# A change to a kernel

A Trainium2 kernel in Tile. Each change is traced through the code before it is run; then its result is given, and at the end why.

## The inputs

From the reference program:

~~~python
D_MODEL = 1024
BATCH = 1
SEQ = 1024
DEPTH = 2
SC_GROUPS = 8
SC_WIDTH = 512
SC_WIDTH_CONV = 3
CF_GROUPS = 8
CF_WIDTH = 512
CF_WIDTH_CONV = 31
EV_IN = 3 * SC_WIDTH + 2 * CF_WIDTH
EV_OUT_IN = SC_WIDTH + CF_WIDTH
LRU_HEADS = 8
LRU_WIDTH = 512
LRU_BLOCK = LRU_WIDTH // LRU_HEADS
LRU_CONV = 4
LRU_C = 8.0
DIL_PATTERNS = ((128, 1), (512, 4), (2048, 16))
N_DIL_GROUPS = len(DIL_PATTERNS)
DIL_HEADS = 4
DIL_HEAD_DIM = 64
DIL_OUT = DIL_HEADS * DIL_HEAD_DIM
DIL_QKV = N_DIL_GROUPS * DIL_OUT
ATTN_BLOCK = 128
OD_IN = 2 * LRU_WIDTH + 3 * DIL_QKV
OD_OUT_IN = LRU_WIDTH + DIL_OUT
D_FF = 2816
FFN_CONV = 3
N_EVEN = (DEPTH + 1) // 2
N_ODD = DEPTH // 2
EPS = 1e-6
kernel_name = "hybrid_conv_lru_dilated_trunk"
_drawn_inputs = setup_inputs
def setup_inputs(seed: int = 0) -> dict:
    key = jax.random.key(seed)
    ks = iter(jax.random.split(key, 40))
    f32 = jnp.float32
    def nrm(shape, fan_in):
        return jax.random.normal(next(ks), shape, f32) * (fan_in ** -0.5)
    def gain(shape):
        return 1.0 + 0.05 * jax.random.normal(next(ks), shape, f32)
    def bias(shape):
        return 0.01 * jax.random.normal(next(ks), shape, f32)
    u = jax.random.uniform(next(ks), (N_ODD, LRU_WIDTH), f32, minval=0.9, maxval=0.999)
    a0 = u ** (1.0 / LRU_C)
    lam = jnp.log(a0) - jnp.log1p(-a0)
    return {
        "x": jax.random.normal(next(ks), (BATCH, SEQ, D_MODEL), f32),
        "mix_norm_g": gain((DEPTH, D_MODEL)),
        "ffn_norm_g": gain((DEPTH, D_MODEL)),
        "ev_w_in": nrm((N_EVEN, D_MODEL, EV_IN), D_MODEL),
        "ev_sc_conv_w": nrm((N_EVEN, SC_WIDTH_CONV, SC_WIDTH), SC_WIDTH_CONV),
        "ev_cf_conv_w": nrm((N_EVEN, CF_WIDTH_CONV, CF_WIDTH), CF_WIDTH_CONV),
        "ev_cf_conv_b": bias((N_EVEN, CF_WIDTH)),
        "ev_cf_ln_g": gain((N_EVEN, CF_WIDTH)),
        "ev_cf_ln_b": bias((N_EVEN, CF_WIDTH)),
        "ev_w_out": nrm((N_EVEN, EV_OUT_IN, D_MODEL), EV_OUT_IN),
        "od_w_in": nrm((N_ODD, D_MODEL, OD_IN), D_MODEL),
        "od_lru_conv_w": nrm((N_ODD, LRU_CONV, LRU_WIDTH), LRU_CONV),
        "od_lru_conv_b": bias((N_ODD, LRU_WIDTH)),
        "od_lru_wa": nrm((N_ODD, LRU_HEADS, LRU_BLOCK, LRU_BLOCK), LRU_BLOCK),
        "od_lru_ba": bias((N_ODD, LRU_WIDTH)),
        "od_lru_wx": nrm((N_ODD, LRU_HEADS, LRU_BLOCK, LRU_BLOCK), LRU_BLOCK),
        "od_lru_bx": bias((N_ODD, LRU_WIDTH)),
        "od_lru_lam": lam,
        "od_q_norm_g": gain((N_ODD, DIL_HEAD_DIM)),
        "od_k_norm_g": gain((N_ODD, DIL_HEAD_DIM)),
        "od_w_out": nrm((N_ODD, OD_OUT_IN, D_MODEL), OD_OUT_IN),
        "ffn_w_gate": nrm((DEPTH, D_MODEL, D_FF), D_MODEL),
        "ffn_w_up": nrm((DEPTH, D_MODEL, D_FF), D_MODEL),
        "ffn_conv_w": nrm((DEPTH, FFN_CONV, D_FF), FFN_CONV),
        "ffn_conv_b": bias((DEPTH, D_FF)),
        "ffn_w_down": nrm((DEPTH, D_FF, D_MODEL), D_FF),
    }
def setup_inputs(seed=0):
    import zlib
    import numpy as np
    out = dict(_drawn_inputs(seed))
    spreads = {}
    factors = {'ev_cf_conv_b': 4.472,
     'ev_cf_ln_b': 8.0,
     'od_lru_conv_b': 2.811,
     'od_lru_ba': 64.0,
     'od_lru_bx': 55.104,
     'od_q_norm_g': 8.0,
     'od_k_norm_g': 8.0,
     'ffn_conv_b': 8.0}
    for name, (base, spread) in spreads.items():
        noise = np.random.default_rng([zlib.crc32(name.encode()), seed]).standard_normal(out[name].shape)
        drawn = base * np.exp(spread * noise) if base else spread * noise
        out[name] = __import__('jax').numpy.asarray(drawn.astype(out[name].dtype))
    for name, factor in factors.items():
        out[name] = (out[name] * factor).astype(out[name].dtype)
    return out
~~~

## The kernel

This version passes the check below. Parts that the changes do not touch are left out, as marked.

~~~python
import math
from contextlib import ExitStack
import numpy as np
import concourse.bass as bass
import concourse.tile as tile
from concourse import mybir
from concourse._compat import with_exitstack
F32 = mybir.dt.float32
F32R = mybir.dt.float32r
AF = mybir.ActivationFunctionType
ALU = mybir.AluOpType
AX = mybir.AxisListType
# ... lines 13 to 16 left out
KD = D // P
EPS = 1e-6
NEG = -1.0e30
DFF = 2816
NF = DFF // P
# ... lines 22 to 35 left out
U_F = (28, 28 + 66 + 26 + 6)
# ... lines 37 to 39 left out
NU = U_F[1] + 66
@with_exitstack
def trunk(ctx, tc, x, wpk, par, wgate, masks, ident, out):
    nc = tc.nc
    cpool = ctx.enter_context(tc.tile_pool(name="cpool", bufs=1))
    hpool = ctx.enter_context(tc.tile_pool(name="hpool", bufs=8))
    xpool = ctx.enter_context(tc.tile_pool(name="xpool", bufs=1))
    npool = ctx.enter_context(tc.tile_pool(name="npool", bufs=1))
    wpool = ctx.enter_context(tc.tile_pool(name="wpool", bufs=4))
    rpool = ctx.enter_context(tc.tile_pool(name="rpool", bufs=2))
    dpool = ctx.enter_context(tc.tile_pool(name="dpool", bufs=1, space=bass.MemoryType.DRAM))
# ... lines 51 to 56 left out
    def g_tile(dt=F32):
        return E["g"].tile([P, 1024], dt, tag="g", name=nm("g"))
    def x_tile(slot, a=4, b=512):
        return xpool.tile([P, a, b], F32, tag=f"x{slot}", name=nm("x"))
    class X:
# ... lines 62 to 68 left out
    def e_tile(dt=F32):
        return E["e"].tile([P, 1024], dt, tag="e", name=nm("e"))
    def mm_tile():
        return E["mm"].tile([P, 1024], F32, tag="mm", name=nm("mm"))
    def tr_tile(shape):
        return E["tr"](shape)
    def open_g(st):
        E["g"] = st.enter_context(tc.tile_pool(name=nm("gp"), bufs=8, reuse_waits="tile"))
    def open_e(st):
        E["e"] = st.enter_context(tc.tile_pool(name=nm("ep"), bufs=7, reuse_waits="tile"))
        E["t"] = lambda: e_tile()[:, 0:512]
    def t_tile():
        return E["t"]()
    def open_side(st):
        for key, bufs in (("hy", 2), ("r2", 2), ("tp", 2)):
            E[key] = st.enter_context(tc.tile_pool(name=nm(key + "p"), bufs=bufs, side="right", reuse_waits="tile"))
        E["t"] = lambda: E["tp"].tile([P, 512], F32, tag="tp", name=nm("tp"))
    def open_gate(st):
        for key, bufs in (("s", 6), ("ts", 4)):
            E[key] = st.enter_context(tc.tile_pool(name=nm(key + "p"), bufs=bufs, side="left", reuse_waits="tile"))
        open_tr(st, 2)
    def open_down(st):
        E["rd"] = st.enter_context(tc.tile_pool(name=nm("rdp"), bufs=8, side="left", reuse_waits="tile"))
        E["ud"] = st.enter_context(
            tc.tile_pool(name=nm("udp"), bufs=2, space=bass.MemoryType.PSUM, reuse_waits="tile"))
# ... lines 94 to 97 left out
        return wpool.tile([P, 4, 512], F32R, tag="w", name=nm("w"))
    def u_tile():
        return E["u"].tile([P, 512], F32, tag="u", name=nm("u"))
    def open_psum(st, mm_bufs, tr_bufs):
        E["mm"] = st.enter_context(
            tc.tile_pool(name=nm("mmp"), bufs=mm_bufs, space=bass.MemoryType.PSUM, reuse_waits="tile"))
        open_tr(st, tr_bufs)
    def open_tr(st, tr_bufs):
        trp = st.enter_context(
            tc.tile_pool(name=nm("trp"), bufs=tr_bufs, space=bass.MemoryType.PSUM, reuse_waits="tile"))
# ... lines 108 to 114 left out
    stw, ste = ExitStack(), ExitStack()
    stp = ExitStack()
    open_g(stw)
    open_e(ste)
    open_psum(stp, 3, 2)
    raws = {}
    def raw_tile():
        return rpool.tile([P, 1024], F32, tag="raw", name=nm("raw"))
    def fetch(u):
        raw = raw_tile()
# ... lines 125 to 130 left out
    def split(raw, alloc, parts=(slice(0, 1024),)):
# ... lines 132 to 137 left out
        raw = raws.pop(u) if u in raws else fetch(u)
        return split(raw, alloc, cuts) if u == U_EVIN else split(raw, alloc)
    xs = [X(2 * hf) for hf in range(2)]
# ... lines 141 to 161 left out
    xscr = [dpool.tile([2, P, KD, 512], F32, name=f"xscr{i}") for i in range(3)]
    fscr = [dpool.tile([NF // 2, 7, P, 512], F32, name=f"fscr{i}") for i in range(2)]
# ... lines 164 to 172 left out
    def mm(o, l, r, st, sp):
        nc.tensor.matmul(o, lhsT=l, rhs=r, start=st, stop=sp)
    def colvec(sm, nt, scale):
# ... lines 176 to 178 left out
        rs = cpool.tile([P, nt], F32, tag=f"rs{nt}", bufs=4, name=nm("rs"))
# ... lines 180 to 225 left out
    class Fast(Norm):
# ... lines 227 to 229 left out
        def tiles(self, name):
            if name not in self.op:
                a = {"T1": hy_tile, "T2": hw_tile, "T3": hw_tile}.get(name, h_tile)
# ... lines 233 to 239 left out
        def put1(self):
# ... lines 241 to 247 left out
            yield
# ... lines 249 to 252 left out
            yield
# ... lines 254 to 256 left out
            yield
# ... lines 258 to 261 left out
            yield
            for k in range(4):
                t4 = x0(4 + k)
                nc.vector.scalar_tensor_tensor(t4, t4, self.gain(4 + k), x1(k), ALU.mult, ALU.subtract)
                self.split("T4", k, t4)
            yield
# ... lines 268 to 288 left out
    def in_first(units, norm, hooks):
        pss, ws = [], []
        for hf in range(2):
            for i, u in enumerate(units):
# ... lines 293 to 295 left out
                in_part(pss[i], ws[i], norm.hT, hf, lambda k: hooks.get((hf, i, k), lambda: None)())
# ... lines 297 to 321 left out
    def r_tile():
        return g_tile(F32R)
    def spill(xs, n):
        def f(hf, c):
            nc.sync.dma_start(xscr[n][hf, :, c, :], xs[hf].c(c))
        return f
    def early_gate(layer, f, alloc=None):
        raw = fetch(U_F[layer] + 2 * f)
        return (raw,) + split(raw, alloc)
    class Weights:
        def __init__(self, u, early=None):
            self.made = {}
            if early is None:
                gate = fetch(u)
            else:
                gate, hi, lo = early
                for name, c in (("A11", slice(0, 512)), ("A12", slice(512, 1024))):
                    self.made[name] = (hi[:, c], lo[:, c])
            up = E["r2"].tile([P, 1024], F32, tag="r2", name=nm("r2"))
            nc.sync.dma_start(up, wpk[u + 1])
            self.s = {"A11": gate[:, 0:512], "A12": gate[:, 512:1024],
                      "A21": up[:, 0:512], "A22": up[:, 512:1024]}
        SUMS = {"S1": ("A21", "A22", ALU.add), "S2": ("S1", "A11", ALU.subtract),
                "S4": ("A12", "S2", ALU.subtract), "S3": ("A21", "A11", ALU.subtract)}
        def get(self, name):
            if name not in self.s:
                a, b, op = self.SUMS[name]
                self.s[name] = E["ts"].tile([P, 512], F32, tag="ts", name=nm("ts"))
                nc.vector.tensor_tensor(self.s[name], self.s[a], self.s[b], op)
            if name in self.made:
                return self.made.pop(name)
            w = E["s"].tile([P, 2, 512], F32R, tag="s", name=nm("s"))
            nc.scalar.copy(w[:, 0, :], self.s[name])
            nc.vector.tensor_sub(w[:, 1, :], self.s[name], w[:, 0, :].bitcast(F32))
            return w[:, 0, :], w[:, 1, :]
    def product(bank, w, b, first):
        (wh, wl), (bh, bl) = w, b
        for k in range(4):
            c = slice(k * P, (k + 1) * P)
            for j, (l, r) in enumerate(((wh[:, c], bh), (wh[:, c], bl), (wl[:, c], bh))):
                nc.tensor.matmul(bank, lhsT=l, rhs=r[:, k, :], start=first and k + j == 0,
                                 stop=k == 3 and j == 2, skip_group_check=True)
    def gate_up(layer, f, norm, w, slots):
        w, op = w or Weights(U_F[layer] + 2 * f), norm.op
        X, Y, Z = u_tile(), u_tile(), u_tile()
        lo, hi = slice(0, 512), slice(512, 1024)
        v, late = {}, []
        def evac(fn):
            late.append(fn) if f < 2 else fn()
        def flush():
            while late:
                late.pop(0)()
        def first():
            wa = x_tile(slots[0])
            v["g"], v["s5"], v["s1"] = wa[:, 0:2, :].rearrange("p a b -> p (a b)"), wa[:, 2, :], wa[:, 3, :]
            nc.scalar.copy(v["s1"], X)
        def gate():
            wb = x_tile(slots[1])
            v["t"], v["d"] = wb[:, 0:2, :].rearrange("p a b -> p (a b)"), wb[:, 2, :]
            g, t = v["g"], v["t"]
            nc.vector.tensor_mul(g, g, norm.br)
            nc.scalar.activation(t, g, AF.Identity, bias=pc(f"fb{layer}", f), scale=pc(f"fw{layer}", 44 + f))
            conv_rest(t, g, lambda i: pc(f"fw{layer}", 22 * i + f), 3)
            nc.scalar.activation(t, t, AF.Silu)
            nc.vector.tensor_mul(t, t, norm.br)
        product(X, w.get("A11"), op["B11"], True)
        evac(first)
        yield
        product(Y, w.get("A12"), op["B21"], True)
        evac(lambda: nc.vector.tensor_add(v["g"][:, lo], v["s1"], Y))
        yield
        product(Z, w.get("S1"), op["T1"], True)
        evac(lambda: nc.scalar.copy(v["s5"], Z))
        yield
        flush()
        s6 = v["s1"]
        product(X, w.get("S2"), op["T2"], False)
        nc.scalar.copy(s6, X)
        yield
        product(Z, w.get("S4"), op["B22"], False)
        nc.vector.tensor_add(v["g"][:, hi], s6, Z)
        if f >= 2:
            gate()
        yield
        s5 = v["s5"]
# ... lines 407 to 416 stand in the diff
            nc.vector.scalar_tensor_tensor(a[:, lo], X, -1.0, t[:, lo], ALU.mult, ALU.mult)
            nc.vector.tensor_add(d, a[:, lo], a[:, hi])
            nc.sync.dma_start(fs[0], a[:, hi])
            nc.sync.dma_start(fs[5], a[:, lo])
            for i in (2, 3, 4):
                nc.sync.dma_start(fs[i], d)
        else:
            nc.vector.tensor_mul(a[:, lo], t[:, lo], X)
            nc.vector.tensor_sub(d, a[:, lo], a[:, hi])
            nc.sync.dma_start(fs[1], a[:, hi])
            nc.sync.dma_start(fs[6], a[:, lo])
            nc.gpsimd.dma_start(fs[3], a[:, lo], accum_op=ALU.add)
            nc.gpsimd.dma_start(fs[5], a[:, lo], accum_op=ALU.add)
            nc.gpsimd.dma_start(fs[4], d, accum_op=ALU.add)
        yield
    def down(layer, xin, make, between):
        NK = NF // 2
        steps = [(l, k) for l in range(4) for k in range(NK)]
        kp, raw, ops = {}, {}, {}
        hk = {}
        def keep(k):
            if k not in kp:
                if k < 2:
                    hk[k] = h_tile().bitcast(F32)
                    kp[k] = hk[k][:, 0:2, :]
                else:
                    q = -(k // 2)
                    if q not in hk:
                        hk[q] = h_tile().bitcast(F32)
                    kp[k] = hk[q][:, 2 * (k % 2):2 * (k % 2) + 2, :]
            return kp[k]
        def load(i):
            l, k = steps[i]
            u = U_F[layer] + 44 + 2 * k
            fs = fscr[layer][k]
            def rd():
                return E["rd"].tile([P, 2, 512], F32, tag="rd", name=nm("rd"))
            def rr():
                return rpool.tile([P, 2, 512], F32, tag="raw", name=nm("raw"))
            def acts(j):
                b = hk[i][:, 2:4, :] if i < 2 else rr() if i < 4 else rd()
                nc.sync.dma_start(b, fs[j:j + 2].rearrange("s p c -> p s c"))
                return b
            if l == 0:
                w = keep(k)
                nc.sync.dma_start(w, wpk[u:u + 2, :, 0:512].rearrange("u p c -> p u c"))
                raw[i] = (w, acts(0))
            elif l == 1:
                w = rd()
                nc.sync.dma_start(w, wpk[u:u + 2, :, 512:1024].rearrange("u p c -> p u c"))
                raw[i] = (w, acts(2))
            elif l == 2:
                w = rd()
                nc.sync.dma_start(w[:, 0, :], wpk[u, :, 512:1024])
                raw[i] = (w, acts(5))
            else:
                w = rd()
                nc.sync.dma_start(w[:, 0, :], wpk[u + 1, :, 512:1024])
                nc.sync.dma_start(w[:, 1, :], fs[4])
                raw[i] = (w,)
        def operands(i):
            l, k = steps[i]
            r, kt = list(raw.pop(i)), kp[k]
            if l == 1:
                w = r[0]
                nc.vector.tensor_add(w[:, 0, :], w[:, 0, :], w[:, 1, :])
                nc.vector.tensor_sub(w[:, 1, :], w[:, 0, :], kt[:, 0, :])
                nc.vector.tensor_sub(kt[:, 1, :], w[:, 1, :], kt[:, 1, :])
            elif l == 2:
                nc.vector.tensor_sub(kt[:, 0, :], kt[:, 0, :], r[0][:, 0, :])
                r[0] = kt
            al = h_tile if i == 0 else hy_tile if i % 3 == 1 else hw_tile
            hi, lo = al(), al()
            for j, src in enumerate(r):
                c = slice(2 * j, 2 * j + 2)
                nc.scalar.copy(hi[:, c, :], src)
                nc.vector.tensor_sub(lo[:, c, :], src, hi[:, c, :].bitcast(F32))
            ops[i] = (hi, lo)
        LA, LO = 4, 2
        load(0)
        load(1)
        yield
        operands(0)
        for i in range(2, LA):
            load(i)
        yield
        xs, done = [X(2 * hf) for hf in range(2)], None
        for hf, h in ((1, 0), (0, 0), (0, 1), (1, 1)):
            for c in (4 * h, 4 * h + 2):
                nc.sync.dma_start(xs[hf].c(c, 2), xin[hf, :, c:c + 2, :])
        M = 4
        bx = [E["tr"]([P, 512]) if m < 2 else u_tile() for m in range(M)]
        bz = [u_tile() for _ in range(M)]
        def times(bank, o, w, b, first):
            hi, lo = o
            for m in range(M):
                c = slice(m * P, (m + 1) * P)
                for j, (l, r) in enumerate(((hi, hi), (hi, lo), (lo, hi))):
                    nc.tensor.matmul(bank[m], lhsT=l[:, w, c], rhs=r[:, b, :], start=first and j == 0,
                                     stop=j == 2, skip_group_check=True)
        def to_x(hf, c, bank, op=ALU.add):
            v = xs[hf].c(c)
            nc.vector.tensor_tensor(v, v, bank, op)
        operands(1)
        for i, (l, k) in enumerate(steps):
            if i + LA < len(steps):
                load(i + LA)
            if i + LO < len(steps):
# ... lines 525 to 531 stand in the diff
                px, pz = (lambda: times(bx, o, l % 2, 2 + l % 2, i == 0),
                          lambda: times(bz, o, 1 - l % 2, 3 - l % 2, k == 0 and l < 2))
                for f in (pz, px) if (l, k) == (2, NK - 1) else (px, pz):
                    f()
            if k < NK - 1:
                continue
            if l == 0:
                for m in range(M):
                    to_x(1, m, bx[m])
                for m in range(M):
                    to_x(1, m, bz[m])
            elif l == 1:
                for m in range(M):
                    to_x(0, m, bx[m])
                for m in range(M):
                    to_x(0, 4 + m, bz[m], ALU.subtract)
            elif l == 2:
# ... lines 549 to 558 stand in the diff
                for m in range(M):
                    done(1, m)
                for m in range(M):
# ... lines 562 to 573 stand in the diff
        (l0, h0), (l1, h1) = norm.xs[0].slots, norm.xs[1].slots
# ... lines 575 to 589 stand in the diff
                d = down(layer, xin, make, between)
                next(d)
            elif n == len(order) - 3:
                next(d)
        st2.close()
        st3 = ExitStack()
        open_down(st3)
        next(d)
        st3.close()
        st.close()
    def mixer0(xs, norm, hooks):
        hT = norm.hT
        us, taps, ptaps = [], [], []
        NPT = 9
        def cf_evac(j, pa, pg):
            sg, t = e_tile(), g_tile()
            nc.vector.tensor_mul(sg, norm.br, pg)
            nc.scalar.activation(sg, sg, AF.Sigmoid)
            nc.vector.tensor_mul(sg, sg, norm.br)
            nc.vector.tensor_mul(t, sg, pa)
            u = e_tile()
            nc.scalar.activation(u, t, AF.Identity, bias=pc("cfb", j), scale=pc("cfw", 4 * 30 + j))
            us.append(u)
            def dve(s):
                return lambda: nc.vector.scalar_tensor_tensor(
                    u[:, s:], t[:, :S - s], pc("cfw", 4 * (30 - s) + j), u[:, s:], ALU.mult, ALU.add)
            box = {}
            def pool(s):
                def f():
                    w = pc("cfw", 4 * (30 - s) + j)
                    if s == 1:
                        box["a"] = g_tile()
                        nc.vector.memset(box["a"][:, 0:1], 0.0)
                        nc.scalar.activation(box["a"][:, 1:], t[:, :S - 1], AF.Identity, scale=w)
                    else:
                        tmp = e_tile()
                        nc.scalar.activation(tmp[:, s:], t[:, :S - s], AF.Identity, scale=w)
                        nc.gpsimd.dma_start(box["a"][:, s:], tmp[:, s:], accum_op=ALU.add)
                return f
            ptaps.extend(pool(s) for s in range(1, NPT + 1))
            taps.extend(dve(s) for s in range(NPT + 1, 31))
            taps.append(lambda: nc.vector.tensor_add(u, u, box["a"]))
        def run(n, m):
            for _ in range(min(m, len(ptaps))):
                ptaps.pop(0)()
            for _ in range(min(n, len(taps))):
                taps.pop(0)()
        cf = [U_EVIN + i for i in range(8)]
        pa0, pg0, pa1 = in_first(cf[:3], norm, hooks)
        cf_evac(0, pa0, pg0)
        run(6, 3)
        pg1 = in_unit(cf[3], hT)
        cf_evac(1, pa1, pg1)
        run(6, 3)
        for j in (2, 3):
            pa = in_unit(cf[2 * j], hT)
            run(6, 3)
            pg = in_unit(cf[2 * j + 1], hT)
            cf_evac(j, pa, pg)
            run(6, 3)
        ysc = []
        for j in range(4):
            u = U_EVIN + 8 + 3 * j
            pcv = in_unit(u, hT)
            c = e_tile()
            nc.vector.tensor_mul(c, norm.br, pcv)
            nc.vector.tensor_mul(c, c, norm.br)
# ... lines 657 to 663 stand in the diff
            run(6, 3)
            pb = in_unit(u + 2, hT)
            nc.vector.tensor_mul(t, t, pb)
            ysc.append(split(t, r_tile))
            run(6, 3)
        run(1000, 1000)
        parts = [(ysc[k], load_w(U_EVOUT + k)) for k in range(4)]
        def out_sc(i):
            out_pair(xs, i // 4, i % 4, parts)
        def colsum(on, sm):
            ps = mm_tile()
            for hf in range(2):
                s = slice(hf * 512, (hf + 1) * 512)
                mm(ps[:, s], on, sm[:, s], True, True)
            return ps
        sm = e_tile()
        nc.gpsimd.tensor_add(sm, us[0], us[1])
        nc.gpsimd.tensor_add(sm, sm, us[2])
        nc.vector.tensor_add(sm, sm, us[3])
        out_sc(0)
        pm = colsum(one1, sm)
        sq = e_tile()
        for j in range(4):
            nc.vector.scalar_tensor_tensor(us[j], pm, -1.0 / 512.0, us[j], ALU.mult, ALU.add)
        for j in range(4):
            if j == 0:
                nc.scalar.activation(sq, us[j], AF.Square)
            else:
                s2 = e_tile()
                nc.scalar.activation(s2, us[j], AF.Square)
                nc.gpsimd.tensor_add(sq, sq, s2)
        for T in (1, 2, 3):
            out_sc(T)
        rs = colvec(sq, 8, 1.0 / 512.0)
        dg = e_tile()
        diag(dg, rs, 8)
        for T in (4, 5):
            out_sc(T)
        pr = colsum(one1, dg)
        vh, vl = rows4(), rows4()
        ycf = []
        for j in range(4):
            nc.vector.tensor_mul(us[j], us[j], pr)
            nc.scalar.activation(us[j], us[j], AF.Silu, bias=pc("lnb", j), scale=pc("lng", j))
            nc.scalar.copy(vh[j], us[j])
            nc.vector.tensor_sub(vl[j], us[j], vh[j].bitcast(F32))
            ycf.append((vh[j], vl[j]))
        for T in (6, 7):
            out_sc(T)
        return [(ycf[k], load_w(U_EVOUT + 4 + k)) for k in range(4)]
    def lru(norm):
        hT = norm.hT
        lam = parm[:, _C["lam"]:_C["lam"] + 4]
        sp = cpool.tile([P, 4], F32, name="sp")
        ab = cpool.tile([P, 4], F32, name="ab")
        z = cpool.tile([P, 4], F32, name="zz")
        z2 = cpool.tile([P, 4], F32, name="z2")
        nc.vector.scalar_tensor_tensor(ab, lam, -1.0, lam, ALU.mult, ALU.min)
# ... lines 722 to 733 left out
        nc.vector.tensor_scalar(sp, sp, 4.0, None, ALU.mult)
        graw = raw_tile()
        nc.sync.dma_start(graw, wgate)
        gh, gl = split(graw, lambda: e_tile(F32R))
        xca, ra = ([t[:, j, :] for t in (x_tile(i, 2, 1024), x_tile(i + 1, 2, 1024)) for j in range(2)] for i in (0, 2))
        def conv(j, px):
            xc = xca[j]
            xb = e_tile()
            nc.vector.tensor_mul(xb, norm.br, px)
            nc.scalar.activation(xc, xb, AF.Identity, bias=pc("lrb", j), scale=pc("lrw", 12 + j))
            conv_rest(xc, xb, lambda i: pc("lrw", 4 * i + j), 4)
            return xc, split(xc, lambda: e_tile(F32R))
        def gates(j, xc, xp):
            xh, xl = xp
            gts = []
            for gi, bn in ((0, "ba"), (1, "bx")):
                c = slice((4 * gi + j) * P, (4 * gi + j + 1) * P)
                gt = g_tile() if gi else ra[j]
                for hf in range(2):
                    s = slice(hf * 512, (hf + 1) * 512)
                    ps = tr_tile([P, 512])
                    mm(ps, gh[:, c], xh[:, s], True, False)
                    mm(ps, gh[:, c], xl[:, s], False, False)
                    mm(ps, gl[:, c], xh[:, s], False, True)
                    nc.scalar.activation(gt[:, s], ps, AF.Sigmoid, bias=pc(bn, j))
                gts.append(gt)
            r, ix = gts
            nc.gpsimd.tensor_mul(ix, ix, xc)
            nc.scalar.activation(r, r, AF.Tanh, scale=sp[:, j:j + 1])
            return r, ix, xc
        def recip(r, ix, rc):
            for q in range(4):
                s = slice(q * 256, (q + 1) * 256)
                nc.vector.tensor_scalar(rc[:, s], r[:, s], 1.0, None, ALU.add)
                nc.vector.reciprocal(rc[:, s], rc[:, s])
        def scan(r, ix, rc):
            nc.scalar.activation(r, r, AF.Sqrt)
            nc.vector.scalar_tensor_tensor(r, r, 2.0, rc, ALU.mult, ALU.mult)
            nc.gpsimd.tensor_mul(ix, ix, r)
            nc.vector.tensor_scalar(rc, rc, 2.0, -1.0, ALU.mult, ALU.add)
            nc.vector.tensor_tensor_scan(r, rc, ix, 0.0, ALU.mult, ALU.add)
            return r
        pxs = in_first([U_LRU + j for j in range(3)], norm,
                       {(1, 0, 4): lambda: norm.prep(1), (1, 1, 2): lambda: norm.spread(1)})
        cv = [conv(j, pxs[j]) for j in range(3)]
        cv.append(conv(3, in_unit(U_LRU + 3, hT)))
        conv_end = last_lo[0].ins
        ys, sts = [], []
        for j in range(4):
            sts.append(gates(j, *cv[j]))
            pg = in_unit(U_LRU + 4 + j, hT)
            y = g_tile()
            nc.vector.tensor_mul(y, norm.br, pg)
            nc.scalar.activation(y, y, AF.Gelu_apprx_tanh)
            ys.append(y)
        for j in range(4):
            with tc.issue_after(conv_end):
                recip(*sts[j])
        for j in range(4):
# ... lines 793 to 801 stand in the diff
        def small(shape, tag, bufs=4, dt=F32):
            return sp_.tile(shape, dt, tag=tag, bufs=bufs, name=nm(tag))
        def pt_tile(shape):
            return pT_.tile(shape, F32, tag="pt", name=nm("pt"))
        def project(g, which, consume):
            u = U_QKV + 6 * g + 2 * which
            ws = [load_w(u), load_w(u + 1)]
            later = defer.pop() if defer else None
            for tt in range(4):
                ps = pM.tile([P, 2, 256], F32, tag="pm", name=nm("pq"))
                for q in range(2):
                    T = 2 * tt + q
                    h = hT[T // 4]
                    o = (T % 4) * P
                    for k in range(KD):
                        wh, wl = ws[k // 4]
                        c = slice((k % 4) * 256, (k % 4 + 1) * 256)
                        hi, lo = h.hi(k)[:, o:o + P], h.lo(k)[:, o:o + P]
                        mm(ps[:, q, :], hi, wh[:, c], k == 0, False)
                        mm(ps[:, q, :], hi, wl[:, c], False, False)
                        mm(ps[:, q, :], lo, wh[:, c], False, k == KD - 1)
                    if q == 1:
                        if later:
                            later()
                        later = consume(tt, ps)
                    yield
            if later:
                defer.append(later)
        defer = []
        def undefer():
            while defer:
                defer.pop(0)()
        def rstd(T):
            return norm1.rs[T // 4][:, T % 4:T % 4 + 1]
        def scaled(tt, dv, ps):
            for q in range(2):
                nc.scalar.activation(dv[:, q, :], ps[:, q, :], AF.Identity, scale=rstd(2 * tt + q))
        def qk_proj(g, which, dst):
            d = DIL[g][1]
            gcol = qgs if which == 0 else pc("kg")
            def consume(tt, ps):
                hv = ps.rearrange("p a b -> p (a b)").rearrange("p (a b) -> p a b", b=DH)
                qn = small([P, 8, DH], "k2", 3)
                ss = small([P, 8], "ss")
                for q in range(2):
                    nc.scalar.activation(qn[:, 4 * q:4 * q + 4, :], hv[:, 4 * q:4 * q + 4, :], AF.Square,
                                         scale=rstd(2 * tt + q))
                nc.vector.tensor_reduce(ss, qn, AX.X, ALU.add)
                nc.gpsimd.tensor_scalar(ss, ss, 1.0 / DH, EPS, ALU.mult, ALU.add)
                nc.gpsimd.tensor_tensor(ss, ss, nhalf, ALU.pow)
                for q in range(2):
                    nc.vector.tensor_scalar(ss[:, 4 * q:4 * q + 4], ss[:, 4 * q:4 * q + 4], rstd(2 * tt + q),
                                            None, ALU.mult)
                nc.vector.tensor_mul(qn, hv, ss.unsqueeze(2).broadcast_to([P, 8, DH]))
                def turn():
                    qf = qn.rearrange("p a b -> p (a b)")
                    tp = pt_tile([P, 2, 2, P])
                    for pr in range(2):
                        for q in range(2):
# ... lines 861 to 868 left out
            yield from project(g, which, consume)
        def v_proj(g, dst):
# ... lines 871 to 880 left out
            yield from project(g, 2, consume)
# ... lines 882 to 894 left out
        def qkv(g, box):
            box["v"] = [g_tile(), g_tile()]
            box["k"], box["q"] = ([t[:, 0, :], t[:, 1, :]] for t in (x_tile(g % 2 * 2, 2, 1024), x_tile(g % 2 * 2 + 1, 2, 1024)))
            yield from v_proj(g, box["v"])
            yield from qk_proj(g, 1, box["k"])
            yield from qk_proj(g, 0, box["q"])
# ... lines 901 to 906 left out
        def attend(g, box, bi, consume):
# ... lines 908 to 910 left out
            def scores():
# ... lines 912 to 922 left out
                elif g == 2:
# ... lines 924 to 1000 left out
        def reload(hf, after):
            xs[hf] = X(2 - 2 * hf)
            for i, t in enumerate(xs[hf].t):
                nc.vector.tensor_copy(t[:, 0:4:2, 0:1].rearrange("p a b -> p (a b)"), after[:, 2 * i:2 * i + 2])
            for c in range(0, KD, 2):
                nc.sync.dma_start(xs[hf].c(c, 2), xscr[1][hf, :, c:c + 2, :])
        yh, yl = rows4(), rows4()
        for j in range(4):
            nc.scalar.copy(yh[j], ys[j])
            nc.vector.tensor_sub(yl[j], ys[j], yh[j].bitcast(F32))
# ... lines 1011 to 1016 left out
        at = {}
        def combine(bi, res):
# ... lines 1019 to 1029 left out
            nc.vector.tensor_reduce(M, z.rearrange("p g h -> p h g"), AX.X, ALU.add)
# ... lines 1031 to 1043 left out
                for c in range(2):
                    nc.tensor.transpose(tp[:, c, :], rg[:, 0, c * P:(c + 1) * P], idt)
                nc.scalar.copy(aq[:, 0:2, o], tp)
                nc.vector.tensor_sub(aq[:, 2:4, o], tp, aq[:, 0:2, o].bitcast(F32))
            return turn
        def out_lru(hf, c):
            ps = pM.tile([P, 512], F32, tag="pm", name=nm("pl"))
            t = slice(hf * 512, (hf + 1) * 512)
            cs = slice(c * P, (c + 1) * P)
            for i, ((ah, al), (wh, wl)) in enumerate(plru):
                mm(ps, wh[:, cs], ah[:, t], i == 0, False)
                mm(ps, wh[:, cs], al[:, t], False, False)
                mm(ps, wl[:, cs], ah[:, t], False, i == 3)
            nc.vector.tensor_add(xs[hf].c(c), xs[hf].c(c), ps)
        def out_att(q, cp):
            ps = pM.tile([P, 2, 256], F32, tag="pm", name=nm("pa"))
            for cc in range(2):
                cs = slice((2 * cp + cc) * P, (2 * cp + cc + 1) * P)
                for i, (wh, wl) in enumerate(patt):
                    mm(ps[:, cc, :], wh[:, cs], at[q][:, i, :], i == 0, False)
                    mm(ps[:, cc, :], wh[:, cs], at[q][:, 2 + i, :], False, False)
                    mm(ps[:, cc, :], wl[:, cs], at[q][:, i, :], False, i == 1)
            xv = xs[q // 2].c(2 * cp, 2)[:, :, (q % 2) * 256:(q % 2 + 1) * 256]
            nc.vector.tensor_add(xv, xv, ps)
        norm = Fast(3, xs)
        keep = spill(xs, 2)
        E["tr"] = pt_tile
        E["t"] = lambda: small([P, 512], "k2", 3)
        att = [attend(0, box[0], bi, combine) for bi in range(8)]
        nmx, tn = {}, {}
        fill = {0: [(out_lru, 0, c) for c in (0, 1)], 1: [(out_lru, 0, c) for c in (2, 3)],
                2: [(out_lru, 0, c) for c in (4, 5)], 3: [(out_lru, 0, 6)], 4: [(out_lru, 0, 7)],
                5: [(out_att, 0, c) for c in (0, 1)], 6: [(out_att, 0, c) for c in (2, 3)],
                7: [(out_att, 1, c) for c in (0, 1)], 8: [(out_att, 1, c) for c in (2, 3)],
                9: [(out_lru, 1, c) for c in range(8)]}
        for n in range(10):
            if n < 8:
                nmx[n] = att[n][0]()
                fetch_R(n)
            if n == 3:
                patt = [load_w(U_ODOUT + 4 + k, r_tile) for k in range(2)]
            if n == 8:
                reload(1, nmx[7])
            f = fill[n]
            if n == 9:
                norm.prep(0)
            for fn, *a in f[:1]:
                fn(*a)
            if 1 <= n <= 8:
                att[n - 1][1]()
            for fn, *a in f[1:]:
                fn(*a)
            if n in (7, 8):
                for c in range(4 * (n - 7), 4 * (n - 7) + 4):
                    keep(0, c)
                    norm.stat(0, c)
                    norm.put0(c)
            if 1 <= n <= 8:
# ... lines 1102 to 1108 stand in the diff
                    out_att(q, cp)
            if h == 0:
# ... lines 1111 to 1117 stand in the diff
            norm.put(hf, c)
    for c in range(KD):
        norm.stat(0, c)
    def second():
        norm.spread(0)
        for c in range(KD):
            norm.stat(1, c)
    parts = mixer0(xs, norm, {(0, 2, 4): lambda: norm.prep(0), (1, 0, 0): second,
                              (1, 1, 4): lambda: norm.prep(1), (1, 2, 2): lambda: norm.spread(1)})
    ste.close()
    st = ExitStack()
    open_side(st)
    norm2 = Fast(2, xs)
    keep = spill(xs, 0)
    for hf in range(2):
# ... lines 1133 to 1139 stand in the diff
                norm2.spread(0)
            for c in (2 * cp, 2 * cp + 1):
                keep(hf, c)
                if hf == 0:
                    norm2.stat(0, c)
                    norm2.put0(c)
    stp.close()
    stw.close()
    box = {}
    def to_mixer1(xs):
        n, keep = Plain(1, xs), spill(xs, 1)
        box["n"] = n
        def f(hf, c):
            keep(hf, c)
            n.stat(hf, c)
            n.put(hf, c)
        return f
# ... lines 1157 to 1163 stand in the diff
    open_e(ste)
# ... lines 1165 to 1179 stand in the diff
def _moving(w):
    return w.reshape(w.shape[0] // P, P, w.shape[1])
def _chan(v):
    v = v.reshape(-1, v.shape[-1] // P, P)
    return v.transpose(2, 0, 1).reshape(P, -1)
def _pack(a):
    ev = _stationary(a["ev_w_in"][0])
    units = []
    for j in range(4):
        units += [ev[12 + j], ev[16 + j]]
    for j in range(4):
        units += [ev[4 + j], ev[8 + j], ev[j]]
    units += list(_moving(a["ev_w_out"][0]))
    def ffn(l):
        g, u = _stationary(a["ffn_w_gate"][l]), _stationary(a["ffn_w_up"][l])
        r = []
        for f in range(NF):
            r += [g[f], u[f]]
        return r + list(_moving(a["ffn_w_down"][l]))
    units += ffn(0)
    w = a["od_w_in"][0]
    units += list(_stationary(w[:, :1024]))
    for g in range(3):
        for which in range(3):
            c0 = 1024 + 768 * which + 256 * g
            m = w[:, c0:c0 + 256].reshape(2, 4, P, 256).transpose(0, 2, 1, 3).reshape(2, P, 1024)
            units += list(m)
    units += list(_moving(a["od_w_out"][0]))
    units += ffn(1)
    wpk = np.stack(units)
    par = np.concatenate(
        [_chan(a["mix_norm_g"]), _chan(a["ffn_norm_g"]), _chan(a["ev_sc_conv_w"][0]), _chan(a["ev_cf_conv_w"][0]), _chan(a["ev_cf_conv_b"]),
         _chan(a["ev_cf_ln_g"]), _chan(a["ev_cf_ln_b"]), _chan(a["od_lru_conv_w"][0]),
         _chan(a["od_lru_conv_b"]), _chan(a["od_lru_ba"]), _chan(a["od_lru_bx"]), _chan(a["od_lru_lam"]),
         np.tile(a["od_q_norm_g"][0], 2)[:, None], np.tile(a["od_k_norm_g"][0], 2)[:, None],
         _chan(a["ffn_conv_w"][0]), _chan(a["ffn_conv_b"][0:1]),
         _chan(a["ffn_conv_w"][1]), _chan(a["ffn_conv_b"][1:2])], axis=1)
    wg = np.zeros((P, 2, 4, P), np.float32)
    for i, n in enumerate(("od_lru_wa", "od_lru_wx")):
        for h in range(8):
            j, hh = h // 2, h % 2
            wg[hh * 64:(hh + 1) * 64, i, j, hh * 64:(hh + 1) * 64] = a[n][0, h]
    wg = wg.reshape(P, 1024)
    q = np.arange(P)[:, None]
    k = np.arange(P)[None, :]
    m = np.zeros((P, 3, P), np.float32)
    m[:, 0] = np.where(k >= q, 0.0, NEG)
    m[:, 1] = np.where(k <= q, 0.0, NEG)
    m[:, 2] = np.where((k <= q) & (k // 64 == q // 64), 0.0, NEG)
    x = a["x"][0].reshape(2, 512, KD, P).transpose(0, 3, 2, 1)
    return {"x": x, "wpk": wpk, "par": par, "wgate": wg, "masks": m,
            "ident": np.eye(P, dtype=np.float32)}
def kernel(**inputs):
    import concourse.bacc as _bacc
    from concourse.bass_utils import run_bass_kernel_spmd as _run
    packed = _pack({k: np.asarray(v) for k, v in inputs.items()})
    nc = _bacc.Bacc("TRN2", target_bir_lowering=False, num_devices=1)
    arrays, args = {}, []
# ... lines 1238 to 1246 left out
~~~

## The check

Each version is built for the chip and then run in the instruction-level simulator with its race detector on. The run must end, and the outputs must be finite and agree with the reference within bounds. A version can fail by a data race, a semaphore race, a deadlock, NaN or inf, wrong values, a read of memory that it has not written, or a refusal by the build. The simulator fills memory that was never written with NaN and refuses most reads of bytes that still belong to an earlier tile. Tile gives a tile its slot at its first write; tiles of one tag take their slots in the order in which the code first writes them, while other ready work may be reordered; a deadlock over slots is found when the kernel is built.

## Change 1, to the kernel above

~~~diff
--- before.py
+++ after.py
@@ -407,10 +407,11 @@
         product(X, w.get("S3"), op["T3"], False)
         nc.vector.tensor_add(s5, s5, X)
         yield
+        product(X, w.get("A22"), op["T4"], False)
         if f < 2:
+            yield
             gate()
         a, t, d = v["g"], v["t"], v["d"]
-        product(X, w.get("A22"), op["T4"], False)
         fs = fscr[layer][f // 2]
         nc.vector.tensor_mul(a[:, hi], t[:, hi], s5)
         if f % 2 == 0:
@@ -525,7 +526,9 @@
                 operands(i + LO)
             o = ops.pop(i)
             if l == 3:
-                if k == 3:
+                if k < 8:
+                    done(0, k)
+                elif k == 9:
                     between(done)
                 times(bz, o, 0, 1, k == 0)
             else:
@@ -549,10 +552,8 @@
                 done = make(xs)
                 for m in range(M):
                     to_x(0, m, bz[m], ALU.subtract)
-                    done(0, m)
                 for m in range(M):
                     to_x(0, 4 + m, bx[m])
-                    done(0, 4 + m)
                 for m in range(M):
                     to_x(1, 4 + m, bx[m])
             else:
@@ -562,12 +563,11 @@
                     to_x(1, 4 + m, bz[m], ALU.subtract)
                     done(1, 4 + m)
         yield
-    def ffn(layer, norm, xin, make, between, st, early):
+    def ffn(layer, norm, xin, make, between, st, w):
         st2 = ExitStack()
         E["u"] = st.enter_context(
             tc.tile_pool(name=nm("up"), bufs=6, space=bass.MemoryType.PSUM, reuse_waits="tile"))
         open_gate(st2)
-        w = [Weights(U_F[layer] + 2 * f, early[f]) for f in range(2)]
         more = norm.put1()
         next(more)
         next(more)
@@ -575,15 +575,16 @@
         slots = (h1, h0), (l0, l1)
         gen = {f: gate_up(layer, f, norm, w[f] if f < 2 else None, slots[f % 2]) for f in range(NF)}
         order = [0, 0, 1, 1, 0, 1, 0, 0, 0, 1, 0, 1, 1]
-        for f in range(2, NF):
+        order += [0, 2, 1, 1] + [2] * 5
+        for f in range(3, NF):
             order += [f, f - 1] + [f] * 5
         order.append(NF - 1)
         for n, f in enumerate(order):
             if n in (5, 7, 9):
                 next(more)
-            elif n == 8:
+            elif n == 11:
                 norm.prep(1)
-            elif n == 10:
+            elif n == 12:
                 norm.spread(1)
             next(gen[f])
             if n == len(order) - 6:
@@ -657,7 +658,7 @@
             run(6, 3)
             px = in_unit(u + 1, hT)
             nc.vector.tensor_mul(c, c, px)
-            t = e_tile()
+            t = g_tile() if j < 2 else e_tile()
             nc.scalar.activation(t, c, AF.Identity, scale=pc("scw", 8 + j))
             conv_rest(t, c, lambda i: pc("scw", 4 * i + j), 3)
             nc.vector.tensor_mul(t, t, norm.br)
@@ -793,9 +794,10 @@
             hs = scan(*sts[j])
             nc.gpsimd.tensor_mul(ys[j], ys[j], hs)
         return ys
-    def attention(ys, norm1, st):
+    def attention(ys, norm1, st, side):
         hT = norm1.hT
-        sp_ = st.enter_context(tc.tile_pool(name="attsb", bufs=2, reuse_waits="tile"))
+        sts = ExitStack()
+        sp_ = sts.enter_context(tc.tile_pool(name="attsb", bufs=2, reuse_waits="tile"))
         pS = st.enter_context(tc.tile_pool(name="pS", bufs=2, space=bass.MemoryType.PSUM, reuse_waits="tile"))
         pT_ = st.enter_context(tc.tile_pool(name="pT", bufs=2, space=bass.MemoryType.PSUM, reuse_waits="tile"))
         pM = st.enter_context(tc.tile_pool(name="pM", bufs=2, space=bass.MemoryType.PSUM, reuse_waits="tile"))
@@ -1102,7 +1104,9 @@
                 tn[n - 1] = att[n - 1][2]()
             if 2 <= n <= 9:
                 tn[n - 2]()
-        early = [early_gate(1, f) for f in range(2)]
+        sts.close()
+        open_side(side)
+        w = [Weights(U_F[1] + 2 * f, early_gate(1, f)) for f in range(2)]
         for h in (0, 2):
             for q in (2, 3):
                 for cp in (h, h + 1):
@@ -1111,7 +1115,7 @@
                 norm.spread(0)
             for c in range(2 * h, 2 * h + 4):
                 keep(1, c)
-        return norm, early
+        return norm, w
     norm = Plain(0, xs)
     for hf in range(2):
         for c in range(KD):
@@ -1133,7 +1137,7 @@
         for cp in range(4):
             out_pair(xs, hf, cp, parts)
             if (hf, cp) == (0, 1):
-                early = [early_gate(0, f, r_tile) for f in range(2)]
+                w = [Weights(U_F[0] + 2 * f, early_gate(0, f, r_tile)) for f in range(2)]
             elif (hf, cp) == (1, 1):
                 norm2.prep(0)
             elif (hf, cp) == (1, 2):
@@ -1157,7 +1161,7 @@
     def between0(done):
         box["n"].prep(0)
         box["n"].spread(0)
-    ffn(0, norm2, xscr[0], to_mixer1, between0, st, early)
+    ffn(0, norm2, xscr[0], to_mixer1, between0, st, w)
     norm = box["n"]
     stw, ste = ExitStack(), ExitStack()
     open_g(stw)
@@ -1165,15 +1169,13 @@
     open_psum(ste, 3, 2)
     ys = lru(norm)
     ste.close()
-    st = ExitStack()
-    norm, early = attention(ys, norm, st)
-    st.close()
+    stp, st = ExitStack(), ExitStack()
+    norm, w = attention(ys, norm, stp, st)
+    stp.close()
     stw.close()
     def to_out(xs):
         return lambda hf, c: nc.sync.dma_start(out[hf, :, c, :], xs[hf].c(c))
-    st = ExitStack()
-    open_side(st)
-    ffn(1, norm, xscr[2], to_out, lambda done: None, st, early)
+    ffn(1, norm, xscr[2], to_out, lambda done: None, st, w)
 def _stationary(w):
     k, n = w.shape
     return w.reshape(k // P, P, n // P, P).transpose(2, 1, 0, 3).reshape(n // P, P, k)
~~~

### Trace

**Step 1. The hunks in order.**
- `gate_up`: `product(X, w.get("A22"), ...)` moves ahead of `gate()`, and for `f < 2` a new `yield` stands between them. It touches bank X, tag `s`, tag `r2`, and x slots.
- `down`, `l == 3`: `done(0, k)` runs for k < 8, and `between(done)` runs at k == 9 instead of k == 3.
- `down`, end of `l == 2`: both `done(0, ..)` calls go.
- `ffn`: takes ready `w`. `order` gains `[0, 2, 1, 1] + [2] * 5`. `prep(1)` and `spread(1)` move to n = 11 and 12.
- `mixer0`: `t` comes from tag `g` for j < 2.
- `attention`: `attsb` gets its own stack `sts`, which closes before the last loop. `open_side(side)` and `Weights` move there.
- Layer 0: `Weights` is built at (0, 1).
- The callers are renamed to match.

**Step 2. Generator counts.** For f < 2 there are now 8 yields, and 7 otherwise. In the base list f0 appears at n = 0,1,4,6,7,8,10 (7) and f1 at 2,3,5,9,11,12 (6). The new piece gives f0 n=13 (8), f2 n=14, f1 n=15,16 (8), and f2 n=17..21 (6 so far). The f=3 row gives f2 its 7th. The last f=21 gets 1+5+1 = 7. No generator is overrun or left short. The tail offsets `len(order) - 6` and `- 3` keep their meaning.

**Step 3. PSUM X across the new yield.** Is X overwritten between A22 (f0 at n=10) and its reading (n=13)? Tag `u` has 6 slots: f0 takes 3 and f1 takes 3. The seventh tile is f2's X, first written at n=14, after `nc.vector.scalar_tensor_tensor(a[:, lo], X, -1.0, ...)` at n=13. f1's A22 at n=15 goes to its own X, read at n=16. Every reader precedes the reuse in code, so Tile orders them.

**Step 4. x slots.** f0's `wb` is `x_tile(h0)`, now first written at n=13. T4 in `put1` reads `x0(4 + k)`, which is h0. The calls to `more` are two before the loop and n=5,7,9, five in all, so T4 is written at n=9, before A22 at n=10 uses `op["T4"]`. f1's `wb` (l1) is written at n=16, after T4's read of `x1(k)`. f2's `first()` takes h1 at n=14; f0's `wa` was last used at n=13. f3 takes l0 at n=22, after f1 ended at n=16. Each successor comes after its predecessor's last user.

**Step 5. Is `norm.br` whole before `gate()`?** f0's gate multiplies all 1024 columns at n=13. `prep(1)` at n=11 and `spread(1)` at n=12 precede it. Neither index is in (5, 7, 9), so the `elif` arms are reached. f1's gate is at n=16.

**Step 6. Tags `s`, `ts`, `r2`.** First writes of `s` around the change run S3f1 (n=12), A11f2 (n=14), A22f1 (n=15), A12f2 (n=17). The old order was A11f2, A22f1, A12f2 as well. `ts` gets no new position. The third `r2` tile, for f2 at n=14, waits for f0's A22 split at n=10. No wait points forward.

**Step 7. `down`.** After `l == 2`, `xs[0]` has received its last `to_x`: the lines for `to_x(0, m, ...)` and `to_x(0, 4 + m, ...)` remain. `done = make(xs)` is set there too, before k=0 of `l == 3`. Trips: k=0 does `done(0, 0)`, k=3 does `done(0, 3)`, k=7 does `done(0, 7)`, k=8 nothing, k=9 `between`, k=10 only the product and the tail. `prep(0)` therefore follows all eight statistics of half 0. Does `done` compete for `h` slots? `operands` takes `h_tile` only at i == 0, and the keep tiles are last read by the `l == 2` operands, all issued before `l == 3` begins its third trip: at l=2, k=10, `operands(i + LO)` is already at l=3, k=1. The new norm's tiles wait only on earlier work.

**Step 8. Tag `g` in `mixer0`, 8 slots.** Call the runs r1, r2, and so on; each does 6 taps and 3 pool taps, and each j has 22 taps. First writes: t0, a0 (r1), t1, t2, a1 (r4), t3, a2 (r7), conv t'0, ysc0 pair, a3 (r10), t'1, ysc1 pair, ysc2 pair, ysc3 pair.
- t0 and a0 end at tap 22, in r4, so t'0 and the ysc0 pair (after r8) have room.
- t1 and a1 end at tap 44, in r8. After r10 the live ones are t2, a2, t3, a3 and the ysc0 pair (6), and t'1 is the seventh.
- t2 and a2 end at tap 66, exactly in r11, and the ysc1 pair is written after r11. Live then: t3, a3, ysc0, t'1, ysc1, that is 7.
- The ysc2 pair after r14 (84 taps) gives t3, a3 and three pairs: 8.
- t3 and a3 end in r15; the ysc3 pair after r17 makes 8.

The tightest place is r11, and `nc.vector.tensor_add(u, u, box["a"])` there closes it. Should t'1 be made to wait for t2, the r11 taps do not read t'1 and stay ready, so no cycle forms. Tag `e` only loses tiles.

**Step 9. Early `Weights`.** Of the pools in `E`, `__init__` itself takes a tile only from `E["r2"]`; the raw tile and its hi and lo come in with `early`. In layer 0 `open_side(st)` stands before it. In layer 1 `open_side(side)` is the line before. `r2` has two slots for two tiles; raw also two. `E["ts"]` and `E["s"]` are first used in `get`, after `open_gate`. The up DMA writes the whole tile before A21 or A22 is read.

**Step 10. Closing `attsb` early.** Which readers follow `sts.close()`? The loop has run `tn[n - 2]()` up to n=9, thus all eight turns. `reload` read `nmx[7]` at n=8. `E["t"]` pointed at `small(..., "k2")`, but `open_side` rebinds it to `tp`, so tiles that norm work takes later come from an open pool; `norm.spread(0)` in the last loop still reads the `k2` tile that `norm.prep(0)` took at n = 9, and a new tile on its bytes must wait for that read. `E["tr"]` is `pt_tile` on pT_, which stays open in `stp`, as does pM for `out_att`. The allocation of `at[q]` is in the lines left out, so its pool cannot be shown. If it were in `attsb`, the printed lines still create no dependency of `out_att` on the side pools' first writes. Nothing printed puts it there.

**Step 11. Space and stack.** Side pools sit on the right; `g` is under `attsb`, so closing `sts`, then `stw`, is last-in first-out. Global pools plus `g` plus side is the set already open together in layer 0 after `ste.close()`. PSUM: `stp.close()` precedes `ffn`, then `u` 6 and `tr` 2 fill the 8 banks that the Trainium skill gives under "PSUM — Partial Sum Buffer".

**Step 12. Weighing.** No printed line gives a race, a starved slot or a stale read. The riskiest new access is the side pools over `attsb` bytes, closed by `reuse_waits="tile"`, under which each new tile waits for the users of its own bytes, `norm.spread(0)` included; its residue is the unseen home of `at`. Next is tag `g` at r11, closed by tap 66. The forecast is that the version will pass.

Verdict before the run: it passes the check (chance of passing: 84 in 100).

### Result

The version passed the check.

## Why change 1 passed

A near version deadlocked:

~~~text
DeadlockException: Deadlock detected!
Tile w_197_1902 (needed by I-1903, InstTensorCopy from kernel.py::134) is waiting for a slot of tag 'w' of pool 'wpool' (bufs=4); all of that tag's slots are held by w_167_1608, w_169_1613, w_171_1618, w_173_1623.
Tile g_165_1603 (needed by I-1605, InstTensorTensor from kernel.py::135) is waiting for a slot of tag 'g' of pool 'gp_1' (bufs=8); all of that tag's slots are held by g_113_998, g_114_999, g_135_1219, g_136_1220, g_151_1422, g_152_1423, g_160_1542, g_164_1602.
[cut]
~~~

From that version to this one:

~~~diff
--- before.py
+++ after.py
@@ -659,5 +659,5 @@
             px = in_unit(u + 1, hT)
             nc.vector.tensor_mul(c, c, px)
-            t = g_tile()
+            t = g_tile() if j < 2 else e_tile()
             nc.scalar.activation(t, c, AF.Identity, scale=pc("scw", 8 + j))
             conv_rest(t, c, lambda i: pc("scw", 4 * i + j), 3)
~~~

The tightest place is tag `g`, with 8 slots, in `mixer0`. Tile's rule, stated with the check: a tile takes its slot at its first write and, as the message shows, a tile waits when all slots of its tag are held. `ysc` keeps a hi and lo tile per j from `split(t, r_tile)`, and `r_tile` is `g_tile(F32R)`. Those pairs stay live until `out_sc` reads them.

In the passing version the three earlier pairs hold 6 slots at j = 3, and the fourth pair makes 8. That fits only because `t = g_tile() if j < 2 else e_tile()` puts the split's source in tag `e`.

In the near version, with `t = g_tile()`, the holders `g_113`/`g_114`, `g_135`/`g_136` and `g_151`/`g_152` are three pairs. By the code's order `g_160` is j = 3's `t` and `g_164` the fourth hi. `g_165`, the lo, is the ninth. `t` is freed only after the subtraction that writes lo has read it, so lo waits on itself. The `w` line is likely a consequence: four `w` tiles feed products that need that lo.

At j = 0 and 1 fewer pairs are live, so `t` fits in `g`.

The trace in hindsight. Step 8 decided it: its live counts (7 after r11, then 8 at the third pair and 8 at the fourth) recount correctly with 22 taps per j and `t` in `e` for j = 2 and 3. One statement there is false: "The tightest place is r11". By its own counts r11 reaches 7 of 8, while the third and fourth pairs reach 8; step 12 repeats it as "closed by tap 66". The line that keeps the last pair within 8 is the `e_tile()` arm for j >= 2.

Step 4 used `x0` and `x1` from left-out lines, and step 10 rightly said that the home of `at` is not printed. The pass settles the doubt over `at` and the side pools for the simulator only; a chip run is not run.

To carry over. When a temporary moves to another pool tag, count that tag's live tiles at each split, with the source still held while its last output is first written. Do the last trip too, when all the kept outputs are live.
